# A change to a kernel

A Trainium2 kernel in Tile. Each change is traced through the code before it is run; then its result is given, and at the end why.

## The inputs

From the reference program:

~~~python
D_MODEL = 1024
BATCH = 1
SEQ = 512
DEPTH = 1
SC_WIDTH = D_MODEL // 4
SC_GROUPS = 4
SC_KERNEL = 3
SB_HEAD_DIM = 64
SB_HEADS = (D_MODEL // 4) // SB_HEAD_DIM
SB_WIDTH = SB_HEADS * SB_HEAD_DIM
SB_BLOCK = 128
SSM_INNER = D_MODEL // 2
SSM_HEAD_DIM = 64
SSM_HEADS = SSM_INNER // SSM_HEAD_DIM
SSM_GROUPS = 2
SSM_STATE = 64
SSM_CONV = 4
SSM_CHUNK = 256
SSM_CONV_DIM = SSM_INNER + 2 * SSM_GROUPS * SSM_STATE
N_BRANCH = 3
FFN_HIDDEN = -(-8 * D_MODEL // (3 * 256)) * 256
NORM_EPS = 1e-6
N_MOD = 6
PROJ_SIZES = (SC_WIDTH, SC_WIDTH, SC_WIDTH,
              SB_WIDTH, SB_WIDTH, SB_WIDTH,
              SSM_INNER, SSM_CONV_DIM, SSM_HEADS,
              D_MODEL, D_MODEL, D_MODEL)
IN_PROJ = sum(PROJ_SIZES)
kernel_name = "hybrid_shortconv_stickbreak_ssd_block"
_drawn_inputs = setup_inputs
def setup_inputs(seed: int = 0) -> dict:
    key = jax.random.key(seed)
    ks = jax.random.split(key, 24)
    f32 = jnp.float32
    def nrm(k, shape, fan_in):
        return jax.random.normal(k, shape, f32) * (fan_in ** -0.5)
    def gain(k, shape):
        return 1.0 + 0.05 * jax.random.normal(k, shape, f32)
    dt0 = jnp.exp(jax.random.uniform(ks[14], (DEPTH, SSM_HEADS), f32,
                                     jnp.log(1e-3), jnp.log(1e-1)))
    return {
        "x": jax.random.normal(ks[0], (BATCH, SEQ, D_MODEL), f32),
        "c": jax.random.normal(ks[1], (BATCH, D_MODEL), f32),
        "mod_w": nrm(ks[2], (DEPTH, D_MODEL, N_MOD * D_MODEL), D_MODEL),
        "mod_b": 0.02 * jax.random.normal(ks[3], (DEPTH, N_MOD * D_MODEL), f32),
        "g_pre_mix": gain(ks[4], (DEPTH, D_MODEL)),
        "g_post_mix": gain(ks[5], (DEPTH, D_MODEL)),
        "g_pre_ffn": gain(ks[6], (DEPTH, D_MODEL)),
        "g_post_ffn": gain(ks[7], (DEPTH, D_MODEL)),
        "w_in": nrm(ks[8], (DEPTH, D_MODEL, IN_PROJ), D_MODEL),
        "sc_conv_w": nrm(ks[9], (DEPTH, SC_KERNEL, SC_WIDTH), SC_KERNEL),
        "ssm_conv_w": nrm(ks[10], (DEPTH, SSM_CONV, SSM_CONV_DIM), SSM_CONV),
        "ssm_conv_b": 0.02 * jax.random.normal(ks[11], (DEPTH, SSM_CONV_DIM), f32),
        "ssm_dt_bias": dt0 + jnp.log(-jnp.expm1(-dt0)),
        "ssm_a_log": jnp.log(jax.random.uniform(ks[12], (DEPTH, SSM_HEADS), f32, 1.0, 16.0)),
        "ssm_d": 1.0 + 0.1 * jax.random.normal(ks[13], (DEPTH, SSM_HEADS), f32),
        "ssm_norm_w": gain(ks[15], (DEPTH, SSM_INNER)),
        "w_sc_out": nrm(ks[16], (DEPTH, SC_WIDTH, D_MODEL), SC_WIDTH),
        "w_sb_out": nrm(ks[17], (DEPTH, SB_WIDTH, D_MODEL), SB_WIDTH),
        "w_ssm_out": nrm(ks[18], (DEPTH, SSM_INNER, D_MODEL), SSM_INNER),
        "w_o": nrm(ks[19], (DEPTH, D_MODEL, D_MODEL), D_MODEL),
        "w_ffn_in": nrm(ks[20], (DEPTH, D_MODEL, 2 * FFN_HIDDEN), D_MODEL),
        "w_ffn_out": nrm(ks[21], (DEPTH, FFN_HIDDEN, D_MODEL), FFN_HIDDEN),
    }
def setup_inputs(seed=0):
    import zlib
    import numpy as np
    out = dict(_drawn_inputs(seed))
    spreads = {}
    factors = {'ssm_conv_b': 8.0, 'ssm_d': 8.0, 'ssm_norm_w': 5.535}
    for name, (base, spread) in spreads.items():
        noise = np.random.default_rng([zlib.crc32(name.encode()), seed]).standard_normal(out[name].shape)
        drawn = base * np.exp(spread * noise) if base else spread * noise
        out[name] = __import__('jax').numpy.asarray(drawn.astype(out[name].dtype))
    for name, factor in factors.items():
        out[name] = (out[name] * factor).astype(out[name].dtype)
    return out
~~~

## The kernel

This version passes the check below. Parts that the changes do not touch are left out, as marked.

~~~python
from contextlib import ExitStack
import concourse.bass as bass
import concourse.tile as tile
from concourse import mybir
from concourse._compat import with_exitstack
F32 = mybir.dt.float32
FR = mybir.dt.float32r
AF = mybir.ActivationFunctionType
ALU = mybir.AluOpType
PSUM = bass.MemoryType.PSUM
P = 128
T = 512
NTB = T // P
D = 1024
KD = D // P
# ... lines 16 to 23 stand in the diff
C_Z, C_XBC, C_DT = 1536, 2048, 2816
C_GATE = (2824, 3848, 4872)
@with_exitstack
def hybrid_block(ctx: ExitStack, tc, x, c, mod_w, mod_b, g_pre_mix, g_post_mix, g_pre_ffn,
                 g_post_ffn, w_in, sc_conv_w, ssm_conv_w, ssm_conv_b, ssm_dt_bias, ssm_a_log,
                 ssm_d, ssm_norm_w, w_sc_out, w_sb_out, w_ssm_out, w_o, w_ffn_in, w_ffn_out,
                 out):
    nc = tc.nc
    vec, act, pool, pe = nc.vector, nc.scalar, nc.gpsimd, nc.tensor
    x, out = x[0], out[0]
    mod_w, mod_b, w_in = mod_w[0], mod_b[0], w_in[0]
# ... lines 35 to 168 stand in the diff
        i = at["use"]
        at["use"] += 1
        while at["split"] < min(i + LOOK, n_pieces):
            split_piece()
        return pieces[i]
    def mod_chunk():
        i = at["raw"]
        at["raw"] += 1
# ... lines 177 to 222 stand in the diff
            pe.matmul(pm[:, j:j + 1], acc[:, j, :], ones[:, 0:1], start=True, stop=True)
        col = sm.tile([P, 2], F32, tag="mcol", name="mcol")
        vec.tensor_scalar(col[:, 0:1], pm[:, 0:1], V[:, R_MODB + k:R_MODB + k + 1], None,
# ... lines 226 to 247 stand in the diff
        act.copy(xp[:, 3:], px[m])
        cv = t2("cv")
        def wcol(k):
            return V[:, R_SSM + 6 * k + m:R_SSM + 6 * k + m + 1]
        vec.tensor_scalar(cv, xp[:, 3:], wcol(3), V[:, R_CB + m:R_CB + m + 1], op0=ALU.mult,
# ... lines 253 to 312 stand in the diff
    vec.scalar_tensor_tensor(e_, dt, -1.0, dt, op0=ALU.mult, op1=ALU.max)
    act.activation(e_, e_, AF.Exp, scale=-1.0)
    r_ = small("r_")
    vec.tensor_scalar(r_, e_, 2.0, None, op0=ALU.add)
    vec.reciprocal(r_, r_)
# ... lines 318 to 322 left out
    for n in (15, 13, 11, 9, 7, 5, 3):
        vec.scalar_tensor_tensor(pl, pl, 1.0 / n, r2, op0=ALU.add, op1=ALU.mult)
    vec.scalar_tensor_tensor(pl, pl, 1.0, r_, op0=ALU.add, op1=ALU.mult)
    vec.tensor_scalar(dt, dt, 0.0, None, op0=ALU.max)
    vec.scalar_tensor_tensor(dt, pl, 2.0, dt, op0=ALU.mult, op1=ALU.add)
    dbg("dt", dt)
    av = cp.tile([P, NTB, 8], F32, name="av")
    vec.tensor_tensor(av, dt, aneg.unsqueeze(1).to_broadcast([P, NTB, 8]), ALU.mult)
    qT = [t2("qT") for _ in range(2)]
    kz = [t2("kz") for _ in range(4)]
# ... lines 333 to 335 left out
    for m in range(2):
        pq = bank("pq")
        cm_tile(pq, piece())
        act.activation(qT[m], pq, AF.Copy, scale=0.125)
# ... lines 340 to 346 left out
    def causal(t_):
        t4 = t_.rearrange("p (h t) -> p h t", h=4)
        pool.affine_select(out=t4, in_=t4, compare_op=ALU.is_gt, fill=0.0, base=0,
                           pattern=[[0, 4], [1, P]], channel_multiplier=-1)
    def attention():
        state = {"sps": [], "atts": []}
        def first(i, cb):
# ... lines 354 to 366 left out
            sh = t2("sb_hi", FR)
            sl = t2("sb_lo", FR)
# ... lines 369 to 387 left out
        def out_step(i, atts):
            qs = slice(i * P, (i + 1) * P)
            po = bank("po")
            for h in range(4):
                r0 = (h % 2) * 64
                for j, (cb, a_) in enumerate(atts):
                    pe.matmul(po[r0:r0 + 64, (h // 2) * P:(h // 2 + 1) * P], vblk(cb, h),
                              a_[:, h * P:(h + 1) * P], start=(j == 0),
                              stop=(j == len(atts) - 1))
            for a in range(2):
                act.copy(ybh[a][:, qs], po[:, a * P:(a + 1) * P])
                vec.tensor_tensor(ybl[a][:, qs], po[:, a * P:(a + 1) * P],
                                  ybh[a][:, qs].bitcast(F32), ALU.subtract)
        pend, out_ = None, None
        for i in range(NTB):
            for cb in range(i, -1, -1):
                nxt = (i, cb) + first(i, cb)
# ... lines 405 to 410 left out
                yield
        if out_ is not None:
            out_step(*out_)
        out_ = second(*pend)
        yield
        out_step(*out_)
# ... lines 417 to 423 stand in the diff
            o = pa[:, tb * 8:(tb + 1) * 8]
            pe.matmul(o, ut, av[:, tb, :], start=True, stop=(tb % 2 == 0))
            if tb % 2:
                pe.matmul(o, ones, av[:, tb - 1, :], start=False, stop=True)
        o = pa[:, 32:40]
        pe.matmul(o, ones, av[:, 0, :], start=True, stop=False)
        pe.matmul(o, ones, av[:, 1, :], start=False, stop=True)
        acs = cp.tile([P, 5, 8], F32, name="acs")
        vec.tensor_copy(acs, pa[:, 0:40].rearrange("p (a n) -> p a n", a=5))
        xdt = []
        for tb in range(NTB):
            pt = bank("ptx")
            for m in range(4):
                pe.transpose(pt[:, m * P:(m + 1) * P], xs[m][:, tb * P:(tb + 1) * P], ident)
            xd = t2("xdt")
            vec.tensor_tensor(v8(xd), v8(pt), dt[:, tb, :].unsqueeze(2).to_broadcast([P, 8, 64]),
                              ALU.mult)
            xdt.append(v8(xd))
            if tb % 2:
                yield
        ptb = bank("ptb")
        for tb in range(2):
            pe.transpose(ptb[:, tb * P:(tb + 1) * P], xs[4][:, tb * P:(tb + 1) * P], ident)
        btok = tp.tile([P, 2, P], F32, name="btok", bufs=1)
        act.copy(btok, ptb[:, 0:256].rearrange("p (a n) -> p a n", a=2))
        pr = bank("pr")
        for tb in range(NTB):
            pe.transpose(pr[0:8, tb * P:(tb + 1) * P], acs[:, tb, :], ident)
# ... lines 452 to 460 left out
        for tb in range(2):
# ... lines 462 to 467 left out
        for g in range(2):
# ... lines 469 to 472 left out
            for ch in range(2):
# ... lines 474 to 481 left out
                for o in (0, 256):
                    blk = m_[:, o:o + P]
                    pool.affine_select(out=blk, in_=blk, compare_op=ALU.is_ge, fill=0.0, base=0,
                                       pattern=[[1, P]], channel_multiplier=-1)
# ... lines 486 to 518 left out
        def apply(h, py, decs, ce):
            rsl = slice((h % 2) * 64, (h % 2) * 64 + 64)
            for ch in range(2):
                for j in range(2):
                    tb = 2 * ch + j
                    n = 256 - j * P
                    pe.matmul(py[rsl, tb * P:tb * P + n], xdt[tb][:, h, :],
                              decs[ch][:, j * 256:j * 256 + n], start=(j == 0),
                              stop=(j == 1 and ch == 0), skip_group_check=True)
            pe.matmul(py[rsl, 256:512], prev[:, h, :], ce[:, 0:256], start=False, stop=True,
                      skip_group_check=True)
            if h % 2:
                m = h // 2
                y = t2("ys")
                vec.scalar_tensor_tensor(y, xs[m], dcol[:, m:m + 1], py, op0=ALU.mult,
                                         op1=ALU.add)
                ys.append(y)
                dbg(f"ys{m}", y)
        prev_h, py = None, None
        for h in range(8):
            cur = decays(h)
            if h:
                if h % 2:
                    py = bank("py")
                apply(h - 1, py, *prev_h)
            prev_h = cur
# ... lines 545 to 550 stand in the diff
            if next(g, "end") == "end":
                sides.remove(g)
    sides += [attention(), ssd()]
    pump()
    yah = [t2("yah", FR) for _ in range(2)]
    yal = [t2("yal", FR) for _ in range(2)]
    cvs = []
    for m in range(2):
        p1 = bank("pscc")
        cm_tile(p1, piece())
        cc = t2("cc")
        act.copy(cc, p1)
        cvs.append(cc)
        pump()
    for m in range(2):
        p2 = bank("pscx")
        cm_tile(p2, piece())
        up = tp.tile([P, T + 3], F32, tag="xp", name="up", bufs=2)
        pool.memset(up[:, 0:2], 0.0)
        vec.tensor_tensor(up[:, 2:T + 2], p2, cvs[m], ALU.mult)
        cv = cvs[m]
        def wcol(k):
            return V[:, R_SC + 2 * k + m:R_SC + 2 * k + m + 1]
        vec.tensor_scalar(cv, up[:, 2:T + 2], wcol(2), None, op0=ALU.mult)
        for k in (1, 0):
            vec.scalar_tensor_tensor(cv, up[:, k:k + T], wcol(k), cv, op0=ALU.mult, op1=ALU.add)
        pump()
    for m in range(2):
        p3 = bank("pscb")
        cm_tile(p3, piece())
        vec.tensor_tensor(cvs[m], p3, cvs[m], ALU.mult)
# ... lines 582 to 588 stand in the diff
        sg = t2("sgz")
        sigm(sg, pz)
        vec.tensor_tensor(sg, sg, pz, ALU.mult)
        zs.append(sg)
        pump()
    def gate():
        pgt = bank("pgt")
        cm_tile(pgt, piece())
        gt = t2("gate")
        sigm(gt, pgt)
        pump()
        return gt
# ... lines 601 to 655 stand in the diff
            acc = None
            for b, (k0, nk, bh, bl) in enumerate(((0, 2, yah, yal), (2, 2, ybh, ybl),
                                                  (4, 4, ych, ycl))):
                pb = bank("pbr")
                for k in range(nk):
                    mm3(pb, hi[:, k0 + k, :], lo[:, k0 + k, :], bh[k], bl[k], k == 0,
                        k == nk - 1)
                gt = gts[2 * b + j]
                vec.tensor_tensor(gt, gt, pb, ALU.mult)
                if b:
                    vec.tensor_tensor(gt, gt, acc, ALU.add)
                acc = gt
            mh.append(t2("mh", FR))
            ml.append(t2("ml", FR))
            split(mh[m], ml[m], acc)
            dbg(f"mg{m}", acc)
# ... lines 672 to 771 stand in the diff
_OUTS = [((1, 512, 1024), 'float32')]
def kernel(**inputs):
    import numpy as _np
    import concourse.bacc as _bacc
    from concourse.bass_utils import run_bass_kernel_spmd as _run
    nc = _bacc.Bacc("TRN2", target_bir_lowering=False, num_devices=1)
    arrays, args = {}, []
    for name in _INS:
        a = _np.ascontiguousarray(inputs[name])
        arrays[f"in_{name}_dram"] = a
        args.append(nc.dram_tensor(f"in_{name}_dram", a.shape, mybir.dt.from_np(a.dtype),
                                   kind="ExternalInput").ap())
    for i, (shape, dtype) in enumerate(_OUTS):
        args.append(nc.dram_tensor(f"out_{i}_dram", shape, mybir.dt.from_np(_np.dtype(dtype)),
                                   kind="ExternalOutput").ap())
# ... lines 787 to 790 left out
~~~

## The check

Each version is built for the chip and then run in the instruction-level simulator with its race detector on. The run must end, and the outputs must be finite and agree with the reference within bounds. A version can fail by a data race, a semaphore race, a deadlock, NaN or inf, wrong values, a read of memory that it has not written, or a refusal by the build. The simulator fills memory that was never written with NaN and refuses most reads of bytes that still belong to an earlier tile. Tile gives a tile its slot at its first write; tiles of one tag take their slots in the order in which the code first writes them, while other ready work may be reordered; a deadlock over slots is found when the kernel is built. The race detector takes semaphore waits and drains, with what follows from them, as order. Queue order serves between TensorE's matmuls and transposes, except in the row-tile case below; on another engine it does not order a compute instruction's write after an earlier compute instruction's read, whatever the distance. It also counts as data races, when nothing orders them, two engines on one PSUM bank and 32-partition quadrant, reads included; two matmuls from different row tiles of one tiling mode into one bank and quadrant; and two Pool instructions in which different Q7 cores both read or both write the same 16 partitions, the cores being counted from each operand's start partition. A wait on an engine's compute instruction covers its earlier compute instructions. Most reads of SBUF or PSUM bytes last written under another tensor's name are refused, padding included.

## Change 1, to the kernel above

~~~diff
--- before.py
+++ after.py
@@ -16,8 +16,9 @@
 FFN = 2816
 MF = FFN // P
 EPS = 1e-6
-NT2 = 39
-LOOK = 2
+NT2 = 31
+LOOK = 3
+LATE = 3
 DBG = None
 C_SCB, C_SCC, C_SCX = 0, 256, 512
 C_Q, C_K, C_V = 768, 1024, 1280
@@ -35,134 +36,114 @@
     w_o, w_ffn_in, w_ffn_out = w_o[0], w_ffn_in[0], w_ffn_out[0]
     w_sc_out, w_sb_out, w_ssm_out = w_sc_out[0], w_sb_out[0], w_ssm_out[0]
     cp = ctx.enter_context(tc.tile_pool(name="cp", bufs=1))
-    wp = ctx.enter_context(tc.tile_pool(name="wp", bufs=3))
+    wp = ctx.enter_context(tc.tile_pool(name="wp", bufs=4))
     sm = ctx.enter_context(tc.tile_pool(name="sm", bufs=2))
+    gp = ctx.enter_context(tc.tile_pool(name="gp", bufs=1))
     ps = ctx.enter_context(tc.tile_pool(name="ps", bufs=8, space=PSUM))
     def bank(name):
         return ps.tile([P, 512], F32, tag="bank", name=name)
     def dbg(name, ap):
         if DBG is not None:
             DBG(nc, name, ap)
+    def half(hf):
+        return slice(hf * 512, hf * 512 + 512)
+    def blk(tb):
+        return slice(tb * P, (tb + 1) * P)
     act.preload_act_table_set("natural_log_exp_and_others")
+    hh = gp.tile([P, KD, T], FR, tag="h_hi", name="hh")
+    hl = gp.tile([P, KD, T], FR, tag="h_lo", name="hl")
+    ma = ExitStack()
+    tp = ma.enter_context(tc.tile_pool(name="tp", bufs=1))
+    def t2(name, dt=F32):
+        return tp.tile([P, 512], dt, tag="t2", name=name, bufs=NT2)
+    c8 = cp.tile([P, KD], F32, name="c8")
+    nc.scalar.dma_start(c8, c[0].rearrange("(p r) -> p r", r=KD))
+    xn = [[t2("xn") for _ in range(2)] for _ in range(NTB)]
+    for tb in range(NTB):
+        for hf in range(2):
+            nc.sync.dma_start(xn[tb][hf], x[blk(tb), half(hf)])
+    rows = cp.tile([P, P], F32, name="rows")
+    R_GMIX, R_MODB, R_SC, R_SSM, R_CB, R_NW = 0, 8, 32, 38, 62, 68
+    early = ((R_GMIX, g_pre_mix), (R_MODB, mod_b[0:2 * D].unsqueeze(0)))
+    late = ((R_SC, sc_conv_w[0]), (R_SSM, ssm_conv_w[0]), (R_CB, ssm_conv_b),
+            (R_NW, ssm_norm_w))
+    def load_rows(eng, parts):
+        for r0, src in parts:
+            s2 = src.rearrange("a (r q) -> (a r) q", q=P)
+            r0 = r0 + 32 if r0 >= 32 else r0
+            eng.dma_start(rows[r0:r0 + s2.shape[0], :], s2)
+    load_rows(nc.scalar, early)
+    eps_c = cp.tile([P, 1], F32, name="eps_c")
+    pool.memset(eps_c, EPS)
+    one_c = cp.tile([P, 1], F32, name="one_c")
+    pool.memset(one_c, 1.0)
     ident = cp.tile([P, P], F32, name="ident")
     pool.memset(ident, 0.0)
     pool.affine_select(out=ident, in_=ident, compare_op=ALU.not_equal, fill=1.0, base=0,
                        pattern=[[-1, P]], channel_multiplier=1)
     ones = cp.tile([P, P], F32, name="ones")
     pool.memset(ones, 1.0)
-    ut = cp.tile([P, P], F32, name="ut")
-    pool.affine_select(out=ut, in_=ones, compare_op=ALU.is_ge, fill=0.0, base=0,
-                       pattern=[[1, P]], channel_multiplier=-1)
-    tmpc = cp.tile([P, P], F32, name="tmpc")
-    pool.memset(tmpc, -1.0)
-    negones = cp.tile([P, P], FR, name="negones")
-    vec.tensor_copy(negones, tmpc)
-    tmpt = cp.tile([P, P], F32, name="tmpt")
-    pool.affine_select(out=tmpt, in_=tmpc, compare_op=ALU.is_ge, fill=0.0, base=0,
-                       pattern=[[-1, P]], channel_multiplier=1)
-    negtri = cp.tile([P, P], FR, name="negtri")
-    vec.tensor_copy(negtri, tmpt)
-    sel32 = wp.tile([40, 8, P], F32, tag="wraw", name="sel32", bufs=3)
-    pool.memset(sel32, 0.0)
-    for b in (0, -32):
-        pool.affine_select(out=sel32, in_=sel32, compare_op=ALU.not_equal, fill=1.0, base=b,
-                           pattern=[[-1, 8], [0, P]], channel_multiplier=1)
-    sel = cp.tile([40, 8, P], FR, name="sel")
-    vec.tensor_copy(sel, sel32)
-    one_c = cp.tile([P, 1], F32, name="one_c")
-    pool.memset(one_c, 1.0)
-    eps_c = cp.tile([P, 1], F32, name="eps_c")
-    pool.memset(eps_c, EPS)
-    c8 = cp.tile([P, KD], F32, name="c8")
-    nc.scalar.dma_start(c8, c[0].rearrange("(p r) -> p r", r=KD))
-    xt = cp.tile([P, NTB, D], F32, name="xt")
-    for tb in range(NTB):
-        nc.sync.dma_start(xt[:, tb, :], x[tb * P:(tb + 1) * P, :])
-    rows = cp.tile([P, P], F32, name="rows")
-    pool.memset(rows, 0.0)
-    R_GMIX, R_GFFN, R_MODB, R_SC, R_SSM, R_CB, R_NW = 0, 8, 16, 64, 70, 94, 100
-    for r0, src in ((R_GMIX, g_pre_mix), (R_GFFN, g_pre_ffn), (R_MODB, mod_b.unsqueeze(0)),
-                    (R_SC, sc_conv_w[0]), (R_SSM, ssm_conv_w[0]), (R_CB, ssm_conv_b),
-                    (R_NW, ssm_norm_w)):
-        n = 1
-        for s in src.shape:
-            n *= s
-        s2 = src.rearrange("a (r q) -> (a r) q", q=P)
-        nc.scalar.dma_start(rows[r0:r0 + n // P, :], s2)
+    onesr = cp.tile([P, P], FR, name="onesr")
+    pool.memset(onesr.bitcast(F32), 1.0)
+    load_rows(nc.gpsimd, late)
     dtb = cp.tile([P, 8], F32, name="dtb")
-    nc.scalar.dma_start(dtb, ssm_dt_bias[0].partition_broadcast(P))
+    nc.gpsimd.dma_start(dtb, ssm_dt_bias[0].partition_broadcast(P))
     aneg = cp.tile([P, 8], F32, name="aneg")
-    nc.scalar.dma_start(aneg, ssm_a_log[0].partition_broadcast(P))
+    nc.gpsimd.dma_start(aneg, ssm_a_log[0].partition_broadcast(P))
     dsk = cp.tile([P, 8], F32, name="dsk")
-    nc.scalar.dma_start(dsk, ssm_d[0].partition_broadcast(P))
-    pv = bank("pv")
-    pe.transpose(pv[:, :P], rows, ident)
-    V = cp.tile([P, P], F32, name="V")
-    vec.tensor_copy(V, pv[:, :P])
-    b1p = cp.tile([P, KD], F32, name="b1p")
-    vec.tensor_scalar(b1p, V[:, R_MODB + 8:R_MODB + 16], 1.0, None, op0=ALU.add)
+    nc.gpsimd.dma_start(dsk, ssm_d[0].partition_broadcast(P))
     sc8 = cp.tile([P, KD], F32, name="sc8")
     act.activation(sc8, c8, AF.Exp, scale=-1.0)
     vec.tensor_scalar(sc8, sc8, 1.0, None, op0=ALU.add)
     vec.reciprocal(sc8, sc8)
     vec.tensor_tensor(sc8, sc8, c8, ALU.mult)
-    act.activation(aneg, aneg, AF.Exp)
-    vec.tensor_scalar(aneg, aneg, -1.0, None, op0=ALU.mult)
-    dcol = cp.tile([P, 4], F32, name="dcol")
-    for m in range(4):
-        vec.tensor_copy(dcol[0:64, m:m + 1], dsk[0:64, 2 * m:2 * m + 1])
-        vec.tensor_copy(dcol[64:128, m:m + 1], dsk[64:128, 2 * m + 1:2 * m + 2])
     def rstd_from(dst, ssum, n):
         act.activation(dst, ssum, AF.Ln, scale=1.0 / n, bias=eps_c)
         act.activation(dst, dst, AF.Exp, scale=-0.5)
-    def mod_acc(acc, mw, nr=KD):
-        vec.tensor_scalar(acc, mw[:, 0], sc8[:, 0:1], None, op0=ALU.mult)
-        for r in range(1, nr):
-            vec.scalar_tensor_tensor(acc, mw[:, r], sc8[:, r:r + 1], acc, op0=ALU.mult,
-                                     op1=ALU.add)
     def split(hi, lo, src):
         act.copy(hi, src)
         vec.tensor_tensor(lo, src, hi.bitcast(F32), ALU.subtract)
+    def mm3(o, whi, wlo, xhi, xlo, start, stop):
+        pe.matmul(o, whi, xhi, start=start, stop=False)
+        pe.matmul(o, whi, xlo, start=False, stop=False)
+        pe.matmul(o, wlo, xhi, start=False, stop=stop)
+    def sigm(dst, src):
+        act.activation(dst, src, AF.Exp, scale=-1.0)
+        act.activation(dst, dst, AF.Ln, bias=one_c)
+        act.activation(dst, dst, AF.Exp, scale=-1.0)
     chunks, pieces, raws = [], [], []
     at = {"dma": 0, "split": 0, "use": 0, "raw": 0}
+    def raw_tile():
+        return wp.tile([P, 2048], F32, tag="wraw", name="wraw", bufs=3)
     def w_cols(src, c0):
-        chunks.append(("cols", [(0, KD, src[:, c0:c0 + 256])], 256, 2))
-    def w_rows(src, r0, nk, fs, ncol):
-        chunks.append(("rows", [(0, nk, src[r0 * P:(r0 + nk) * P, fs])], ncol,
+        chunks.append(("cols", [[(0, KD, src[:, c0:c0 + 256])]], 256, 2))
+    def w_rows(src, k0, nk, fs, ncol):
+        chunks.append(("rows", [[(0, nk, src[k0 * P:(k0 + nk) * P, fs])]], ncol,
                        nk * ncol // 1024))
     def load_chunk():
-        kind, parts, ncol, npc = chunks[at["dma"]]
+        kind, groups, ncol, npc = chunks[at["dma"]]
         at["dma"] += 1
-        raw = wp.tile([P, 2048], F32, tag="wraw", name="wraw", bufs=3)
-        raw = raw.rearrange("p (k n) -> p k n", n=ncol)
-        if kind == "pair":
-            for j, (k0, nk, src) in enumerate(parts):
-                nc.sync.dma_start(raw[:, :, j * P:(j + 1) * P],
-                                  src.rearrange("(k p) n -> p k n", p=P))
-            parts, kind = [], "cols"
-        for k0, nk, src in parts:
-            pat = "(p k) n -> p k n" if kind == "mod" else "(k p) n -> p k n"
-            nc.sync.dma_start(raw[:, k0:k0 + nk, :], src.rearrange(pat, k=nk))
+        got = []
+        for parts in groups:
+            raw = raw_tile().rearrange("p (k n) -> p k n", n=ncol)
+            for k0, nk, src in parts:
+                pat = "(p k) n -> p k n" if kind == "mod" else "(k p) n -> p k n"
+                nc.sync.dma_start(raw[:, k0:k0 + nk, :], src.rearrange(pat, k=nk))
+            got.append(raw)
         if kind == "mod":
-            raws.append(raw)
+            raws.append(got[0])
         for j in range(npc):
-            pieces.append((kind, raw, ncol, j))
+            for raw in got:
+                pieces.append((kind, raw, ncol, j))
     def split_piece():
         while at["split"] >= len(pieces):
             load_chunk()
         kind, raw, ncol, j = pieces[at["split"]]
-        n = {"cols": P, "v": 264, "rows": ncol}[kind]
-        nk = 1024 // ncol if kind != "cols" else KD
-        hi = wp.tile([P, 1056], FR, tag="whi", name="whi")[:, 0:nk * n]
-        lo = wp.tile([P, 1056], FR, tag="wlo", name="wlo")[:, 0:nk * n]
-        hi = hi.rearrange("p (k n) -> p k n", n=n)
-        lo = lo.rearrange("p (k n) -> p k n", n=n)
-        if kind == "cols":
-            split(hi, lo, raw[:, :, j * P:(j + 1) * P])
-        else:
-            split(hi[:, :, 0:ncol], lo[:, :, 0:ncol], raw[:, j * nk:(j + 1) * nk, :])
-        if kind == "v":
-            split(hi[:, :, 256:264], lo[:, :, 256:264], wdr[:, j * nk:(j + 1) * nk, :])
+        n = P if kind == "cols" else ncol
+        nk = 1024 // n
+        hi = wp.tile([P, 1024], FR, tag="whi", name="whi").rearrange("p (k n) -> p k n", n=n)
+        lo = wp.tile([P, 1024], FR, tag="wlo", name="wlo").rearrange("p (k n) -> p k n", n=n)
+        split(hi, lo, raw[:, :, blk(j)] if kind == "cols" else raw[:, j * nk:(j + 1) * nk, :])
         pieces[at["split"]] = (hi, lo)
         at["split"] += 1
     def piece():
@@ -177,46 +158,40 @@
         while len(raws) <= i:
             load_chunk()
         return raws[i]
-    def mm3(o, whi, wlo, xhi, xlo, start, stop):
-        pe.matmul(o, whi, xhi, start=start, stop=False)
-        pe.matmul(o, whi, xlo, start=False, stop=False)
-        pe.matmul(o, wlo, xhi, start=False, stop=stop)
-    gp = ctx.enter_context(tc.tile_pool(name="gp", bufs=1))
-    hh = gp.tile([P, KD, T], FR, tag="h_hi", name="hh")
-    hl = gp.tile([P, KD, T], FR, tag="h_lo", name="hl")
-    G2 = gp.tile([P, D], F32, name="G2")
-    ma = ExitStack()
-    tp = ma.enter_context(tc.tile_pool(name="tp", bufs=NT2))
-    def t2(name, dt=F32, tag="t2", bufs=NT2):
-        return tp.tile([P, 512], dt, tag=tag, name=name, bufs=bufs)
-    ss = sm.tile([P, NTB, 2], F32, name="ss1")
-    rs = sm.tile([P, NTB], F32, name="rs1")
-    xn = [[t2("xn") for _ in range(2)] for _ in range(NTB)]
+    def mod_acc(acc, mw):
+        vec.tensor_scalar(acc, mw[:, 0], sc8[:, 0:1], None, op0=ALU.mult)
+        for r in range(1, KD):
+            vec.scalar_tensor_tensor(acc, mw[:, r], sc8[:, r:r + 1], acc, op0=ALU.mult,
+                                     op1=ALU.add)
+    ss = sm.tile([P, NTB, 2], F32, name="ss1", bufs=1)
+    rs = sm.tile([P, NTB], F32, name="rs1", bufs=1)
     for tb in range(NTB):
         for hf in range(2):
-            fs = slice(hf * 512, hf * 512 + 512)
-            act.activation(xn[tb][hf], xt[:, tb, fs], AF.Square,
-                           accum_out=ss[:, tb, hf:hf + 1])
+            sq = t2("sqx")
+            act.activation(sq, xn[tb][hf], AF.Square, accum_out=ss[:, tb, hf:hf + 1])
     vec.tensor_tensor(rs, ss[:, :, 0], ss[:, :, 1], ALU.add)
     rstd_from(rs, rs, D)
-    for tb in range(NTB):
-        for hf in range(2):
-            fs = slice(hf * 512, hf * 512 + 512)
-            vec.tensor_scalar(xn[tb][hf], xt[:, tb, fs], rs[:, tb:tb + 1], None, op0=ALU.mult)
+    pv = bank("pv")
+    pe.transpose(pv[:, 0:32], rows[0:32, :], ident[0:32, 0:32])
+    V = cp.tile([P, 72], F32, name="V")
+    vec.tensor_copy(V[:, 0:32], pv[:, 0:32])
+    b1p = cp.tile([P, KD], F32, name="b1p")
+    vec.tensor_scalar(b1p, V[:, R_MODB + 8:R_MODB + 16], 1.0, None, op0=ALU.add)
     px = [bank(f"xbc{m}") for m in range(6)]
     for k in range(KD):
-        mwt = wp.tile([P, KD, 2, P], F32, tag="wraw", name="mw", bufs=3)
+        mwt = raw_tile().rearrange("p (r j n) -> p r j n", r=KD, j=2)
         for j in range(2):
             nc.sync.dma_start(
                 mwt[:, :, j, :],
                 mod_w[:, j * D + k * P:j * D + (k + 1) * P].rearrange("(p r) n -> p r n", r=KD))
-        wr = wp.tile([P, 768], F32, tag="wraw", name="wxr", bufs=3)
-        nc.sync.dma_start(wr, w_in[k * P:(k + 1) * P, C_XBC:C_XBC + 768])
-        wh = wp.tile([P, 768], FR, tag="whi", name="wxh")
-        wl = wp.tile([P, 768], FR, tag="wlo", name="wxl")
-        split(wh, wl, wr)
+        wr = tp.tile([P, 768], F32, tag="wxr", name="wxr", bufs=2)
+        nc.sync.dma_start(wr, w_in[blk(k), C_XBC:C_XBC + 768])
         acc = sm.tile([P, 2, P], F32, tag="macc", name="macc")
         mod_acc(acc, mwt)
+        if k % 4 == 0:
+            for tb in range(NTB):
+                vec.tensor_scalar(xn[tb][k // 4], xn[tb][k // 4], rs[:, tb:tb + 1], None,
+                                  op0=ALU.mult)
         pt = bank("pt")
         pm = bank("pm")
         for j in range(2):
@@ -226,22 +201,51 @@
                           op0=ALU.add)
         vec.tensor_scalar(col[:, 1:2], pm[:, 1:2], b1p[:, k:k + 1],
                           V[:, R_GMIX + k:R_GMIX + k + 1], op0=ALU.add, op1=ALU.mult)
+        wh = wp.tile([P, 768], FR, tag="whi", name="wxh")
+        wl = wp.tile([P, 768], FR, tag="wlo", name="wxl")
+        act.copy(wh, wr)
+        pool.tensor_tensor(wl, wr, wh.bitcast(F32), ALU.subtract)
         for tb in range(NTB):
-            pe.transpose(pt[:, tb * P:(tb + 1) * P],
-                         xn[tb][k // 4][:, (k % 4) * P:(k % 4 + 1) * P], ident)
+            pe.transpose(pt[:, blk(tb)], xn[tb][k // 4][:, blk(k % 4)], ident)
         h32 = t2("h32")
         act.activation(hh[:, k, :], pt, AF.Identity, scale=col[:, 1:2], bias=col[:, 0:1])
         act.activation(h32, pt, AF.Identity, scale=col[:, 1:2], bias=col[:, 0:1])
         vec.tensor_tensor(hl[:, k, :], h32, hh[:, k, :].bitcast(F32), ALU.subtract)
         for m in range(6):
-            mm3(px[m], wh[:, m * P:(m + 1) * P], wl[:, m * P:(m + 1) * P], hh[:, k, :],
-                hl[:, k, :], k == 0, k == KD - 1)
+            mm3(px[m], wh[:, blk(m)], wl[:, blk(m)], hh[:, k, :], hl[:, k, :], k == 0,
+                k == KD - 1)
     dbg("hh", hh.bitcast(F32))
-    def sigm(dst, src):
-        act.activation(dst, src, AF.Exp, scale=-1.0)
-        act.activation(dst, dst, AF.Ln, bias=one_c)
-        act.activation(dst, dst, AF.Exp, scale=-1.0)
-    xs = [None] * 6
+    pv = bank("pv2")
+    pe.transpose(pv[:, 32:72], rows[64:104, :], ident[64:104, 64:104])
+    vec.tensor_copy(V[:, 32:72], pv[:, 32:72])
+    ut = tp.tile([P, P], F32, name="ut")
+    pool.affine_select(out=ut, in_=ones, compare_op=ALU.is_ge, fill=0.0, base=0,
+                       pattern=[[1, P]], channel_multiplier=-1)
+    negones = tp.tile([P, P], FR, name="negones")
+    pool.memset(negones.bitcast(F32), -1.0)
+    tmpt = t2("tmpt")
+    pool.affine_select(out=tmpt[:, 0:P], in_=negones.bitcast(F32), compare_op=ALU.is_ge, fill=0.0,
+                       base=0, pattern=[[-1, P]], channel_multiplier=1)
+    negtri = tp.tile([P, P], FR, name="negtri")
+    vec.tensor_copy(negtri, tmpt[:, 0:P])
+    sel = tp.tile([40, 8, P], FR, name="sel")
+    for q in range(2):
+        s_ = t2("sel32")
+        s4 = s_[0:40].rearrange("p (h t) -> p h t", h=4)
+        pool.memset(s4, 0.0)
+        for b in (0, -32):
+            pool.affine_select(out=s4, in_=s4, compare_op=ALU.not_equal, fill=1.0,
+                               base=b - 4 * q, pattern=[[-1, 4], [0, P]], channel_multiplier=1)
+        vec.tensor_copy(sel[:, 4 * q:4 * q + 4, :], s4)
+    act.activation(aneg, aneg, AF.Exp)
+    vec.tensor_scalar(aneg, aneg, -1.0, None, op0=ALU.mult)
+    dcol = cp.tile([P, 4], F32, name="dcol")
+    d2 = dsk.rearrange("p (m e) -> p m e", e=2)
+    vec.tensor_copy(dcol[0:64, :], d2[0:64, :, 0])
+    vec.tensor_copy(dcol[64:128, :], d2[64:128, :, 1])
+    x16 = gp.tile([P, 8, T], F32, tag="x16", name="xs")
+    xs = [x16[:, m, :] for m in range(6)]
+    vt = [x16[:, 6 + m, :] for m in range(2)]
     for m in (4, 5, 0, 1, 2, 3):
         xp = tp.tile([P, T + 3], F32, tag="xp", name="xp", bufs=2)
         pool.memset(xp[:, 0:3], 0.0)
@@ -253,60 +257,71 @@
                           op1=ALU.add)
         for k in (2, 1, 0):
             vec.scalar_tensor_tensor(cv, xp[:, k:k + T], wcol(k), cv, op0=ALU.mult, op1=ALU.add)
-        xs[m] = t2("xs")
         sigm(xs[m], cv)
         pool.tensor_tensor(xs[m], cv, xs[m], ALU.mult)
         dbg(f"xs{m}", xs[m])
     def cm_tile(pt, w):
         for k in range(KD):
             mm3(pt, w[0][:, k, :], w[1][:, k, :], hh[:, k, :], hl[:, k, :], k == 0, k == KD - 1)
-    wdr = cp.tile([P, KD, 8], F32, name="wdr")
-    nc.scalar.dma_start(wdr, w_in[:, C_DT:C_DT + 8].rearrange("(k p) n -> p k n", p=P))
-    chunks.append(("v", [(0, KD, w_in[:, C_V:C_V + 256])], 256, 2))
     def w_mod(part, q4):
         n0 = part * D + q4 * 256
-        chunks.append(("mod", [(0, KD, mod_w[:, n0:n0 + 256])], 256, 0))
+        chunks.append(("mod", [[(0, KD, mod_w[:, n0:n0 + 256])]], 256, 0))
     def w_proj(mp):
         cs = slice(mp * 256, (mp + 1) * 256)
-        chunks.append(("cols", [(0, 2, w_sc_out[:, cs]), (2, 2, w_sb_out[:, cs]),
-                                (4, 4, w_ssm_out[:, cs])], 256, 2))
-    mods = [(p_, q4) for p_ in (2, 3, 4, 5) for q4 in range(4)]
+        chunks.append(("cols", [[(0, 2, w_sc_out[:, cs]), (2, 2, w_sb_out[:, cs]),
+                                 (4, 4, w_ssm_out[:, cs])]], 256, 2))
+    mods = [(p_, q4) for p_ in (2, 3, 4) for q4 in range(4)]
+    MODS_AT = (1, 1, 2)
+    w_rows(w_in, 0, KD, slice(C_V, C_V + 256), 256)
     for c0 in (C_Q, C_K, C_SCC, C_SCX, C_SCB, C_Z, C_Z + 256):
         w_cols(w_in, c0)
     for b in range(3):
         w_cols(w_in, C_GATE[b])
+    nm = 0
     for mp in range(4):
-        for j in range(3):
+        for b in range(3):
             if mp < 3:
-                w_cols(w_in, C_GATE[j] + (mp + 1) * 256)
-            w_mod(*mods[4 * mp + j])
-        w_mod(*mods[4 * mp + 3])
+                w_cols(w_in, C_GATE[b] + (mp + 1) * 256)
+                for _ in range(MODS_AT[b]):
+                    w_mod(*mods[nm])
+                    nm += 1
         w_proj(mp)
     for _ in range(2):
         for kp in range(4):
             w_rows(w_o, 2 * kp, 2, slice(0, D), D)
-    for m in range(MF):
-        chunks.append(("pair", [(0, KD, w_ffn_in[:, m * P:(m + 1) * P]),
-                                (0, KD, w_ffn_in[:, FFN + m * P:FFN + (m + 1) * P])], 256, 2))
+    for mp in range(MF // 2):
+        chunks.append(("cols", [[(0, KD, w_ffn_in[:, o + mp * 256:o + (mp + 1) * 256])]
+                                for o in (0, FFN)], 256, 2))
     for hf in range(2):
         for k0 in range(0, MF, 4):
-            w_rows(w_ffn_out, k0, min(4, MF - k0), slice(hf * 512, hf * 512 + 512), 512)
-    n_pieces = sum(ch[3] for ch in chunks)
-    vt = [t2("vt") for _ in range(2)]
+            w_rows(w_ffn_out, k0, min(4, MF - k0), half(hf), 512)
+            if hf == 0 and k0 // 4 < 4:
+                w_mod(5, k0 // 4)
+    n_pieces = sum(ch[3] * len(ch[1]) for ch in chunks)
     dt = cp.tile([P, NTB, 8], F32, name="dt")
-    pvts = [bank("pvt") for _ in range(NTB)]
-    for k in range(KD):
-        if k % 4 == 0:
-            vh, vl = piece()
-        for tb in range(NTB):
-            tsl = slice(tb * P, (tb + 1) * P)
-            mm3(pvts[tb][:, 0:264], hh[:, k, tsl], hl[:, k, tsl], vh[:, k % 4, :],
-                vl[:, k % 4, :], k == 0, k == KD - 1)
+    wdr = cp.tile([P, KD, 8], F32, name="wdr")
+    nc.gpsimd.dma_start(wdr, w_in[:, C_DT:C_DT + 8].rearrange("(k p) n -> p k n", p=P))
+    wdh = cp.tile([P, KD, 8], FR, name="wdh")
+    wdl = cp.tile([P, KD, 8], FR, name="wdl")
+    split(wdh, wdl, wdr)
+    pdt = bank("pdt")
+    for tb in range(NTB):
+        for k in range(KD):
+            mm3(pdt[:, tb * 8:tb * 8 + 8], hh[:, k, blk(tb)], hl[:, k, blk(tb)], wdh[:, k, :],
+                wdl[:, k, :], k == 0, k == KD - 1)
+    vec.tensor_tensor(dt, pdt[:, 0:32].rearrange("p (t n) -> p t n", n=8),
+                      dtb.unsqueeze(1).to_broadcast([P, NTB, 8]), ALU.add)
+    pvts = [bank("pvt") for _ in range(2)]
+    vws = [piece(), piece()]
+    for tb in range(NTB):
+        for k in range(KD):
+            vh, vl = vws[k // 4]
+            mm3(pvts[tb // 2][:, (tb % 2) * 256:(tb % 2) * 256 + 256], hh[:, k, blk(tb)],
+                hl[:, k, blk(tb)], vh[:, k % 4, :], vl[:, k % 4, :], k == 0, k == KD - 1)
+    for a in range(2):
+        act.copy(vt[a], pvts[a])
     def vblk(tb, h):
         return vt[tb // 2][:, (tb % 2) * 256 + h * 64:(tb % 2) * 256 + h * 64 + 64]
-    for tb in range(NTB):
-        vec.tensor_tensor(dt[:, tb, :], pvts[tb][:, 256:264], dtb, ALU.add)
-        act.copy(vt[tb // 2][:, (tb % 2) * 256:(tb % 2) * 256 + 256], pvts[tb][:, 0:256])
     def small(name):
         return sm.tile([P, NTB, 8], F32, tag="dts", name=name, bufs=4)
     e_ = small("e_")
@@ -417,7 +432,10 @@
         yield
     def v8(t):
         return t.rearrange("p (h d) -> p h d", h=8)
-    ys = []
+    ys, zs = [], []
+    yc16 = gp.tile([P, 8, T], FR, tag="x16", name="yc")
+    ych = [yc16[:, m, :] for m in range(4)]
+    ycl = [yc16[:, 4 + m, :] for m in range(4)]
     def ssd():
         pa = bank("pa")
         for tb in range(NTB):
@@ -545,6 +563,31 @@
             yield
         apply(7, py, *prev_h)
         yield
+        while len(zs) < 4:
+            yield
+        for g in range(2):
+            sqs = []
+            for j in range(2):
+                m = 2 * g + j
+                vec.tensor_tensor(ys[m], ys[m], zs[m], ALU.mult)
+                sq = t2("sqy")
+                act.activation(sq, ys[m], AF.Square)
+                sh, sl = t2("sqh", FR), t2("sql", FR)
+                split(sh, sl, sq)
+                sqs += [sh, sl]
+            yield
+            pg = bank("pg")
+            for j in range(4):
+                pe.matmul(pg, onesr, sqs[j], start=(j == 0), stop=(j == 3))
+            rg = t2("rg")
+            rstd_from(rg, pg, 256)
+            for j in range(2):
+                m = 2 * g + j
+                vec.scalar_tensor_tensor(ys[m], ys[m], V[:, R_NW + m:R_NW + m + 1], rg,
+                                         op0=ALU.mult, op1=ALU.mult)
+                split(ych[m], ycl[m], ys[m])
+                dbg(f"yc{m}", ys[m])
+        yield
     sides = []
     def pump():
         for g in list(sides):
@@ -582,7 +625,6 @@
         split(yah[m], yal[m], cvs[m])
         dbg(f"ya{m}", cvs[m])
         pump()
-    zs = []
     for m in range(4):
         pz = bank("pzz")
         cm_tile(pz, piece())
@@ -601,55 +643,40 @@
     gts = [gate() for _ in range(6)]
     while sides:
         pump()
-    ych = [t2("ych", FR) for _ in range(4)]
-    ycl = [t2("ycl", FR) for _ in range(4)]
-    for g in range(2):
-        pg = bank("pg")
-        for j in range(2):
-            m = 2 * g + j
-            vec.tensor_tensor(ys[m], ys[m], zs[m], ALU.mult)
-            sq = t2("sqy")
-            act.activation(sq, ys[m], AF.Square)
-            pe.matmul(pg, ones, sq, start=(j == 0), stop=(j == 1))
-        rg = t2("rg")
-        rstd_from(rg, pg, 256)
-        for j in range(2):
-            m = 2 * g + j
-            vec.scalar_tensor_tensor(ys[m], ys[m], V[:, R_NW + m:R_NW + m + 1], rg,
-                                     op0=ALU.mult, op1=ALU.mult)
-            split(ych[m], ycl[m], ys[m])
-            dbg(f"yc{m}", ys[m])
     G1, SH, SC = ([t2(n) for _ in range(2)] for n in ("G1", "SH", "SC"))
-    G2h = [G2[:, 0:512], G2[:, 512:1024]]
-    rows_of = {2: (G1, g_post_mix, 0.0), 3: (SH, None, 0.0), 4: (SC, g_pre_ffn, 1.0),
-               5: (G2h, g_post_ffn, 0.0)}
+    rows_of = {2: (G1, g_post_mix, 0.0), 3: (SH, None, 0.0), 4: (SC, g_pre_ffn, 1.0)}
     def mod_step(part, q4):
         dsts, gain, plus = rows_of[part]
         n0 = part * D + q4 * 256
         if gain is not None and q4 % 2 == 0:
-            nc.scalar.dma_start(dsts[q4 // 2],
+            nc.gpsimd.dma_start(dsts[q4 // 2],
                                 gain[0, q4 * 256:q4 * 256 + 512].partition_broadcast(P))
         dst = dsts[q4 // 2][:, (q4 % 2) * 256:(q4 % 2) * 256 + 256]
         brow = sm.tile([1, 256], F32, tag="brow", name="brow", bufs=2)
-        nc.scalar.dma_start(brow, mod_b[n0:n0 + 256].unsqueeze(0))
-        mwt = mod_chunk()
+        nc.gpsimd.dma_start(brow, mod_b[n0:n0 + 256].unsqueeze(0))
         acc = sm.tile([P, 256], F32, tag="macc", name="macc2")
-        mod_acc(acc, mwt)
+        mod_acc(acc, mod_chunk())
         vec.tensor_tensor(acc[0:1, :], acc[0:1, :], brow, ALU.add)
+        ah = sm.tile([P, 256], FR, tag="mah", name="mah", bufs=1)
+        al = sm.tile([P, 256], FR, tag="mal", name="mal", bufs=1)
+        split(ah, al, acc)
         pm = bank("pmr")
-        pe.matmul(pm[:, 0:256], ones, acc, start=True, stop=True)
+        pe.matmul(pm[:, 0:256], onesr, ah, start=True, stop=False)
+        pe.matmul(pm[:, 0:256], onesr, al, start=False, stop=True)
         if gain is None:
             act.copy(dst, pm[:, 0:256])
         else:
             vec.scalar_tensor_tensor(dst, pm[:, 0:256], plus, dst, op0=ALU.add, op1=ALU.mult)
     mh, ml = [], []
+    nm = 0
     for mp in range(4):
         nxt = []
         for b in range(3):
             if mp < 3:
                 nxt += [gate(), gate()]
-            mod_step(*mods[4 * mp + b])
-        mod_step(*mods[4 * mp + 3])
+                for _ in range(MODS_AT[b]):
+                    mod_step(*mods[nm])
+                    nm += 1
         for j in range(2):
             m = 2 * mp + j
             hi, lo = piece()
@@ -672,100 +699,135 @@
         gts = nxt
     h2h = gp.tile([P, KD, T], FR, tag="h_hi", name="h2h")
     h2l = gp.tile([P, KD, T], FR, tag="h_lo", name="h2l")
+    x1 = gp.tile([P, NTB, D], F32, tag="x16", name="x1")
+    for tb in range(NTB):
+        nc.gpsimd.dma_start(x1[:, tb, :], x[blk(tb), :])
+    def wo_mm(pos, tb, w, k):
+        for hf in range(2):
+            mm3(pos[hf], mh[k][:, blk(tb)], ml[k][:, blk(tb)], w[0][:, 0, half(hf)],
+                w[1][:, 0, half(hf)], k == 0, k == KD - 1)
+    def x1_chain(tb, pos):
+        st = sm.tile([P, 6], F32, tag="st", name="st", bufs=4)
+        for hf in range(2):
+            sq = t2("sq2")
+            act.activation(sq, pos[hf], AF.Square, accum_out=st[:, hf:hf + 1])
+        vec.tensor_tensor(st[:, 0:1], st[:, 0:1], st[:, 1:2], ALU.add)
+        rstd_from(st[:, 2:3], st[:, 0:1], D)
+        xms = []
+        for hf in range(2):
+            t_ = t2("t2k")
+            xv = x1[:, tb, half(hf)]
+            vec.scalar_tensor_tensor(t_, pos[hf], st[:, 2:3], G1[hf], op0=ALU.mult,
+                                     op1=ALU.mult)
+            vec.tensor_tensor(xv, xv, t_, ALU.add)
+            act.activation(t_, xv, AF.Square, accum_out=st[:, 3 + hf:4 + hf])
+            xm = t2("xm")
+            pool.tensor_tensor(xm, xv, SC[hf], ALU.mult)
+            xms.append(xm)
+        vec.tensor_tensor(st[:, 3:4], st[:, 3:4], st[:, 4:5], ALU.add)
+        rstd_from(st[:, 5:6], st[:, 3:4], D)
+        for hf in range(2):
+            vec.scalar_tensor_tensor(xms[hf], xms[hf], st[:, 5:6], SH[hf], op0=ALU.mult,
+                                     op1=ALU.add)
+        return xms
+    def h2_tiles(tb, xms):
+        for q in range(2):
+            pt = bank("pt2")
+            for j in range(4):
+                pe.transpose(pt[:, blk(j)], xms[q][:, blk(j)], ident)
+            p3 = pt.rearrange("p (k t) -> p k t", k=4)
+            dst = slice(4 * q, 4 * q + 4)
+            act.copy(h2h[:, dst, blk(tb)], p3)
+            vec.tensor_tensor(h2l[:, dst, blk(tb)], p3, h2h[:, dst, blk(tb)].bitcast(F32),
+                              ALU.subtract)
+    todo = []
     for tp2 in range(2):
-        pos = [[bank("pwo") for _ in range(2)] for _ in range(2)]
-        for kp in range(4):
-            w2 = [piece(), piece()]
-            for a in range(2):
-                tb = 2 * tp2 + a
-                tsl = slice(tb * P, (tb + 1) * P)
-                for kk in range(2):
-                    k = 2 * kp + kk
-                    for hf in range(2):
-                        fs = slice(hf * 512, hf * 512 + 512)
-                        mm3(pos[a][hf], mh[k][:, tsl], ml[k][:, tsl], w2[kk][0][:, 0, fs],
-                            w2[kk][1][:, 0, fs], k == 0, k == KD - 1)
-        for a in range(2):
-            tb = 2 * tp2 + a
-            tsl = slice(tb * P, (tb + 1) * P)
-            st = sm.tile([P, 6], F32, tag="st", name="st", bufs=4)
-            for hf in range(2):
-                sq = t2("sq2")
-                act.activation(sq, pos[a][hf], AF.Square, accum_out=st[:, hf:hf + 1])
-            vec.tensor_tensor(st[:, 0:1], st[:, 0:1], st[:, 1:2], ALU.add)
-            rstd_from(st[:, 2:3], st[:, 0:1], D)
-            for hf in range(2):
-                fs = slice(hf * 512, hf * 512 + 512)
-                t_ = t2("t2k")
-                vec.scalar_tensor_tensor(t_, pos[a][hf], st[:, 2:3], G1[hf], op0=ALU.mult,
-                                         op1=ALU.mult)
-                vec.tensor_tensor(xt[:, tb, fs], xt[:, tb, fs], t_, ALU.add)
-                act.activation(t_, xt[:, tb, fs], AF.Square, accum_out=st[:, 3 + hf:4 + hf])
-            vec.tensor_tensor(st[:, 3:4], st[:, 3:4], st[:, 4:5], ALU.add)
-            rstd_from(st[:, 5:6], st[:, 3:4], D)
-            for q in range(2):
-                fs = slice(q * 512, q * 512 + 512)
-                xm = t2("xm")
-                vec.scalar_tensor_tensor(xm, xt[:, tb, fs], st[:, 5:6], SC[q], op0=ALU.mult,
-                                         op1=ALU.mult)
-                vec.tensor_tensor(xm, xm, SH[q], ALU.add)
-                pt = bank("pt2")
-                for j in range(4):
-                    pe.transpose(pt[:, j * P:(j + 1) * P], xm[:, j * P:(j + 1) * P], ident)
-                p3 = pt.rearrange("p (k t) -> p k t", k=4)
-                act.copy(h2h[:, 4 * q:4 * q + 4, tsl], p3)
-                vec.tensor_tensor(h2l[:, 4 * q:4 * q + 4, tsl], p3,
-                                  h2h[:, 4 * q:4 * q + 4, tsl].bitcast(F32), ALU.subtract)
-    dbg("x1", xt)
+        tbs = (2 * tp2, 2 * tp2 + 1)
+        pos = {tb: [bank("pwo") for _ in range(2)] for tb in tbs}
+        ws = {}
+        for k in range(KD - LATE):
+            ws[k] = piece()
+            for tb in tbs:
+                wo_mm(pos[tb], tb, ws[k], k)
+            if todo and k >= 2:
+                h2_tiles(*todo.pop(0))
+        for k in range(KD - LATE, KD):
+            ws[k] = piece()
+        for tb in tbs:
+            for k in range(KD - LATE, KD):
+                wo_mm(pos[tb], tb, ws[k], k)
+            todo.append((tb, x1_chain(tb, pos[tb])))
+    def ffn_mm(pt, w, ts, first, last):
+        for k in range(KD):
+            mm3(pt[:, ts], w[0][:, k, :], w[1][:, k, :], h2h[:, k, ts], h2l[:, k, ts], k == 0,
+                k == KD - 1)
+    lo_t, hi_t, all_t = slice(0, 256), slice(256, 512), slice(0, 512)
+    pf = {}
+    fw = {}
+    for i in range(4):
+        pf[i], fw[i] = bank("pf"), piece()
+        ffn_mm(pf[i], fw[i], lo_t, True, False)
+        if i == 1:
+            h2_tiles(*todo.pop(0))
+    h2_tiles(*todo.pop(0))
+    dbg("x1", x1)
     ma.close()
     fp = ctx.enter_context(tc.tile_pool(name="fp", bufs=1))
     fq = ctx.enter_context(tc.tile_pool(name="fq", bufs=2))
     fh = fp.tile([P, MF, T], FR, name="fh")
     fl = fp.tile([P, MF, T], FR, name="fl")
-    for mp in range(MF // 2):
-        for j in range(2):
-            m = 2 * mp + j
+    for i in range(4):
+        ffn_mm(pf[i], fw[i], hi_t, False, True)
+    for m in range(MF):
+        if m < 2:
+            pg, pu = pf[2 * m], pf[2 * m + 1]
+        else:
             pg, pu = bank("pfg"), bank("pfu")
             for pt in (pg, pu):
-                hi, lo = piece()
-                for k in range(KD):
-                    mm3(pt, hi[:, k, :], lo[:, k, :], h2h[:, k, :], h2l[:, k, :], k == 0,
-                        k == KD - 1)
-            f = fq.tile([P, T], F32, tag="f", name="f")
-            sigm(f, pg)
-            vec.tensor_tensor(f, f, pg, ALU.mult)
-            vec.tensor_tensor(f, f, pu, ALU.mult)
-            split(fh[:, m, :], fl[:, m, :], f)
-    so = sm.tile([P, NTB, 4], F32, name="so")
+                ffn_mm(pt, piece(), all_t, True, True)
+        f = fq.tile([P, T], F32, tag="f", name="f")
+        sigm(f, pg)
+        vec.tensor_tensor(f, f, pg, ALU.mult)
+        vec.tensor_tensor(f, f, pu, ALU.mult)
+        split(fh[:, m, :], fl[:, m, :], f)
+    so = sm.tile([P, NTB, 4], F32, name="so", bufs=1)
     y0 = gp.tile([P, NTB, 512], F32, tag="h_hi", name="y0")
-    KG = 4
+    tt = gp.tile([P, 8, 512], F32, tag="h_lo", name="tt")
+    G2 = [tt[:, 0, :], tt[:, 1, :]]
+    rows_of[5] = (G2, g_post_ffn, 0.0)
+    def fo_mm(o, tb, w, k0):
+        for k in range(2):
+            mm3(o, fh[:, k0 + k, blk(tb)], fl[:, k0 + k, blk(tb)], w[0][:, k, :], w[1][:, k, :],
+                k0 + k == 0, k0 + k == MF - 1)
+    NPF = MF // 2
     for hf in range(2):
-        fs = slice(hf * 512, hf * 512 + 512)
         acc = [bank(f"pfo{tb}") for tb in range(NTB)]
-        for k0 in range(0, MF, KG):
-            nk = min(KG, MF - k0)
-            w2 = [piece() for _ in range(nk // 2)]
+        ws = {}
+        for i in range(NPF - LATE):
+            w = piece()
             for tb in range(NTB):
-                tsl = slice(tb * P, (tb + 1) * P)
-                for k in range(nk):
-                    wh, wl = w2[k // 2]
-                    mm3(acc[tb], fh[:, k0 + k, tsl], fl[:, k0 + k, tsl], wh[:, k % 2, :],
-                        wl[:, k % 2, :], k0 + k == 0, k0 + k == MF - 1)
+                fo_mm(acc[tb], tb, w, 2 * i)
+            if hf == 0 and i % 2 == 1 and i // 2 < 4:
+                mod_step(5, i // 2)
+        for i in range(NPF - LATE, NPF):
+            ws[i] = piece()
         for tb in range(NTB):
-            sq = fq.tile([P, 512], F32, tag="f", name="sq4")
-            act.activation(sq, acc[tb], AF.Square, accum_out=so[:, tb, hf:hf + 1])
+            for i in range(NPF - LATE, NPF):
+                fo_mm(acc[tb], tb, ws[i], 2 * i)
+            act.activation(tt[:, 2 + tb, :], acc[tb], AF.Square, accum_out=so[:, tb, hf:hf + 1])
             if hf == 0:
-                vec.tensor_tensor(y0[:, tb, :], acc[tb], G2[:, fs], ALU.mult)
-    for tb in range(NTB):
-        vec.tensor_tensor(so[:, tb, 2:3], so[:, tb, 0:1], so[:, tb, 1:2], ALU.add)
-        rstd_from(so[:, tb, 3:4], so[:, tb, 2:3], D)
-        y1 = fq.tile([P, 512], F32, tag="f", name="y1")
-        vec.scalar_tensor_tensor(y1, acc[tb], so[:, tb, 3:4], G2[:, 512:1024], op0=ALU.mult,
-                                 op1=ALU.mult)
-        vec.scalar_tensor_tensor(xt[:, tb, 0:512], y0[:, tb, :], so[:, tb, 3:4],
-                                 xt[:, tb, 0:512], op0=ALU.mult, op1=ALU.add)
-        vec.tensor_tensor(xt[:, tb, 512:1024], xt[:, tb, 512:1024], y1, ALU.add)
-        nc.sync.dma_start(out[tb * P:(tb + 1) * P, :], xt[:, tb, :])
+                vec.tensor_tensor(y0[:, tb, :], acc[tb], G2[0], ALU.mult)
+                continue
+            xa, xb = x1[:, tb, 0:512], x1[:, tb, 512:1024]
+            y1 = tt[:, 6 + tb % 2, :]
+            vec.tensor_tensor(y1, acc[tb], G2[1], ALU.mult)
+            vec.tensor_tensor(so[:, tb, 2:3], so[:, tb, 0:1], so[:, tb, 1:2], ALU.add)
+            rstd_from(so[:, tb, 3:4], so[:, tb, 2:3], D)
+            vec.scalar_tensor_tensor(xa, y0[:, tb, :], so[:, tb, 3:4], xa, op0=ALU.mult,
+                                     op1=ALU.add)
+            nc.sync.dma_start(out[blk(tb), 0:512], xa)
+            vec.scalar_tensor_tensor(xb, y1, so[:, tb, 3:4], xb, op0=ALU.mult, op1=ALU.add)
+            nc.scalar.dma_start(out[blk(tb), 512:1024], xb)
 _INS = ['x', 'c', 'mod_w', 'mod_b', 'g_pre_mix', 'g_post_mix', 'g_pre_ffn', 'g_post_ffn', 'w_in',
         'sc_conv_w', 'ssm_conv_w', 'ssm_conv_b', 'ssm_dt_bias', 'ssm_a_log', 'ssm_d',
         'ssm_norm_w', 'w_sc_out', 'w_sb_out', 'w_ssm_out', 'w_o', 'w_ffn_in', 'w_ffn_out']
~~~

### Trace

1. Hunks in order.
 - Constants: `NT2` 39 to 31, `LOOK` 2 to 3, new `LATE = 3`.
 - Setup: `wp` bufs 4; `gp` and `tp` move up; x goes straight into `xn` (t2 tiles); `rows` loses its memset and gets a new layout with `early` and `late` loads; `onesr` is new.
 - Weight stream: chunks carry groups, `raw_tile` has 3 slots, and pieces are always 1024 wide.
 - Norm and modulation loop: the transpose of `rows` splits into `rows[0:32]` and `rows[64:104]`; `V` is 72 wide; `wr` gets tag wxr; `wl` moves to Pool.
 - After it: `ut`, `negones`, `negtri`, `sel` are built later; `x16` holds `xs` and `vt`.
 - dt has its own bank `pdt`; `pvts` shrink to two banks.
 - ssd: `yc16` reuses tag x16, and the norm tail moves into the generator.
 - Tail: `x1` on tag x16, the w_o and FFN loops split with `LATE`, `tt` on tag h_lo, `y0` on h_hi, and output DMAs on two queues.

2. `rows` layout: are all rows read by the transposes written? `R_GMIX, R_MODB, R_SC, R_SSM, R_CB, R_NW = 0, 8, 32, 38, 62, 68`. `g_pre_mix` is [1, 1024], so `s2` has 8 rows, 0 to 7. `mod_b[0:2 * D].unsqueeze(0)` is [1, 2048], because `mod_b` was already indexed by `[0]`; `s2` has 16 rows, 8 to 23. The early loads end at row 23.
 The late loads shift by 32: sc_conv_w [3, 256] gives 6 rows at 64 to 69; ssm_conv_w [4, 768] gives 24 rows at 70 to 93; ssm_conv_b gives 6 rows at 94 to 99; ssm_norm_w gives 4 rows at 100 to 103. Rows 64 to 103 are complete and match `rows[64:104, :]` exactly.
 The first transpose is `pe.transpose(pv[:, 0:32], rows[0:32, :], ident[0:32, 0:32])`. It takes 32 partitions, and rows 24 to 31 are in none of the loads.

3. Is there another writer of rows 24 to 31? The removed lines include `pool.memset(rows, 0.0)`. The new text has `rows = cp.tile([P, P], F32, name="rows")` followed only by `load_rows` calls. `cp` is the first pool, entered for the whole kernel, with bufs=1 and a name used once, so nothing earlier filled those bytes legitimately. They are 8 partitions by 512 bytes of never-written SBUF, which the simulator holds as NaN.

4. Does it matter that `V[:, 24:32]` is unused? The uses are `R_MODB + k` (8 to 15), `b1p` from 16 to 23, `R_GMIX + k` (0 to 7), and 32 upward. The columns are not consumed by name. Yet the transpose itself reads the bytes. The Trainium skill's TensorE page describes the operation as a matmul of the data with the identity, `in.T @ identity`. If evaluated as a product sum, NaN times 0 is NaN in every column of `pv[:, 0:32]`, so shift and scale are NaN. If moved exactly, columns 24 to 31 hold NaN and `vec.tensor_copy(V[:, 0:32], pv[:, 0:32])` reads them. Either way the read of unwritten memory occurs on every schedule, once, early in the kernel.

5. Slots in the FFN opening: four `fw` pieces are held while `LOOK = 3` splits two more. Base b: the call for b+3 writes b+4 and b+5, which need the whi slots of b and b+1. Those are last read by `ffn_mm(pf[i], fw[i], hi_t, ...)`, which stands later in the code. That matmul needs `h2_tiles`, which uses banks and t2 tiles but no whi slot, so ready work can pass the waiting split. No cycle is seen. Raw tiles: one chunk takes two of three, and both are released by splits of b to b+3; the next pair follows.

6. Is `yc16` written before attention has read `vt` in the same x16 slot? Attention has 10 pair yields, one more, and ends at its 12th step at the latest by the printed lines. ssd needs at least 2 yields for xdt, 8 for heads and one after `apply(7, ...)`, so group 0 starts at step 12 at the earliest and writes `ych` at step 13 at the earliest. Within a pump attention goes first. `zs` reaches 4 before pump 11. The readers precede the write; lines 405 to 410 are left out, so this rests on the printed yields.

7. PSUM groups in shared banks. `pf` runs lo_t to its stop, then hi_t with a start that clears bits of the bank; lo data stays and receives no further addition. `pvts` and `pdt` likewise finish one column range before the next, since tb is the outer loop. The second start harms nothing.

8. Piece order: for a two-group chunk the loop is j outer and raw inner, giving gate, up, gate, up. `pg, pu = pf[2 * m], pf[2 * m + 1]` agrees. `MODS_AT` sums to 4, times 3 values of mp is 12 `mods`, equal to the list length; part 5 comes with four `w_mod` among the `w_ffn_out` chunks and four `mod_step(5, ...)`.

9. Other operands: `pool.tensor_tensor(wl, wr, wh.bitcast(F32), ...)` is all SBUF, legal for Pool. `tt` and `y0` take the slots of `h2l` and `h2h` after the last FFN matmul. The transpose at `rows[64:104]` starts at 64, a legal row start, with fully written rows.

10. Weighing. Step 3 is certain on every schedule and occurs before the first modulation column; no other fault was established. The expected report is a read of memory never written, rows 24 to 31 of `rows`. The same defect could instead be reported as NaN on the way, which is the nearest alternative.

Verdict before the run: it reads memory that it has not written, or goes out of bounds (chance of passing: 10 in 100).

### Result

The version produced NaN or inf.

~~~text
NonfiniteError: pv_146 has 1024 nan elements, 25%
~~~

## Trying a fix

Steps 2 to 4 of the trace found this fault: `pv_146` is the output of the first transpose of `rows`. Its 32 columns times 128 partitions make 4096 elements; columns 24 to 31, from the unwritten rows, make 1024, the reported 25%.

~~~diff
--- before.py
+++ after.py
@@ -173,7 +173,7 @@
     rstd_from(rs, rs, D)
     pv = bank("pv")
-    pe.transpose(pv[:, 0:32], rows[0:32, :], ident[0:32, 0:32])
+    pe.transpose(pv[:, 0:24], rows[0:24, :], ident[0:24, 0:24])
     V = cp.tile([P, 72], F32, name="V")
-    vec.tensor_copy(V[:, 0:32], pv[:, 0:32])
+    vec.tensor_copy(V[:, 0:24], pv[:, 0:24])
     b1p = cp.tile([P, KD], F32, name="b1p")
     vec.tensor_scalar(b1p, V[:, R_MODB + 8:R_MODB + 16], 1.0, None, op0=ALU.add)
~~~

Rows 0 to 23 are exactly what the two early loads write, and the copy takes exactly the 24 columns that the transpose now fills. `V[:, 24:32]` stays unwritten, but every printed use ends at column 23 or begins at 32. The transpose still starts at partition 0 and adds no tile or space. The first message came early in the run, so a later race or wrong value, hidden so far, is the main remaining risk. Chance of passing: 84 in 100.

The patched version passed the check.

The pass confirms the cause and ends the worry that the first message hid another failure in this check; the version was not run on a chip. The patch cures the fault: the transpose and the copy now stop at written row and column 23. It adds no order and gives up nothing of the change. No other printed place needs the same mend. `V[:, 24:32]` is now unwritten and unread.

## Why change 1 failed

The rule is the check's own: memory never written is NaN, and a version fails by NaN. Before the change, `pool.memset(rows, 0.0)` gave a value to each row that no DMA filled, so the transpose of all of `rows` read only written bytes.

For a chip the harm is unclear. The printed code uses no `V` column from 24 to 31, so leftovers there would be harmless if each stays in its own column. The Trainium skill's TensorE page describes the transpose as a product with the identity; if a stale NaN pattern went through such a product sum, it could reach the good columns.

The trace in hindsight. The cause was reached; steps 2 and 3 decided it. The report expected first was a refused read of unwritten memory, with NaN named as the nearest alternative; the message is the NaN report.

The result settles step 4's doubt for the simulator: only a quarter of the elements are NaN, so the values moved without spreading, and shift and scale stay clean there.

Step 5, "the call for b+3 writes b+4 and b+5", is false: with `LOOK = 3` each call splits one piece further, so b+2 splits b+4 and b+3 splits b+5. Step 6, "10 pair yields, one more", misses the final `yield` after `out_step(*out_)`: there are 12, though the last work is still in step 12.

Step 6 rested partly on left-out lines. No second fault was named, and the patched version showed none.

To carry over. When a change removes a memset from a tile filled by several DMAs and repacks its rows, list the rows each load writes and compare them with every row that a later instruction reads, a transpose included, even where the resulting values are unused.
